# A change to a kernel

A Trainium2 kernel in Tile. Each change is traced through the code before it is run; then its result is given, and at the end why.

## The inputs

From the reference program:

~~~python
D_MODEL = 2048
BATCH = 1
SEQ = 256
DEPTH = 1
N_MEM = 256
RET_HEADS = 8
RET_QK_DIM = 128
RET_V_DIM = 256
D_RET_QK = RET_HEADS * RET_QK_DIM
D_RET_V = RET_HEADS * RET_V_DIM
RET_CHUNK = 128
RNN_WIDTH = D_MODEL
RNN_BLOCKS = 16
RNN_BLOCK = RNN_WIDTH // RNN_BLOCKS
RNN_CONV = 4
RG_C = 8.0
XA_HEADS = 4
XA_HEAD_DIM = D_MODEL // XA_HEADS
D_FF = 5632
FFN_CONV = 3
ROPE_BASE = 10000.0
NORM_EPS = 1e-6
GN_EPS = 1e-5
MAX_POS_OFFSET = 1024
kernel_name = "hybrid_retention_rglru_gated_merge"
~~~

The reference program's inputs, by name, type and shape:

~~~text
x: float32 [1, 256, 2048]
mem: float32 [1, 256, 2048]
positions: int32 [1, 256]
norm_mix_w: float32 [1, 2048]
w_in: float32 [1, 2048, 14336]
ret_gn_w: float32 [1, 2048]
rnn_conv_w: float32 [1, 4, 2048]
rnn_conv_b: float32 [1, 2048]
rg_w_a: float32 [1, 16, 128, 128]
rg_b_a: float32 [1, 2048]
rg_w_x: float32 [1, 16, 128, 128]
rg_b_x: float32 [1, 2048]
rg_lambda: float32 [1, 2048]
w_proj_ret: float32 [1, 2048, 2048]
w_proj_rnn: float32 [1, 2048, 2048]
w_mix_out: float32 [1, 2048, 2048]
norm_xa_w: float32 [1, 2048]
norm_mem_w: float32 [1, 2048]
xa_w_q: float32 [1, 2048, 2048]
xa_w_k: float32 [1, 2048, 2048]
xa_w_v: float32 [1, 2048, 2048]
xa_w_o: float32 [1, 2048, 2048]
norm_ffn_w: float32 [1, 2048]
ffn_w_up: float32 [1, 2048, 11264]
ffn_conv_w: float32 [1, 3, 11264]
ffn_conv_b: float32 [1, 11264]
ffn_w_down: float32 [1, 5632, 2048]
final_norm_w: float32 [2048]
~~~

## The kernel

This version passes the check below. Parts that the changes do not touch are left out, as marked.

~~~python
from contextlib import ExitStack
import numpy as np
import concourse.bass as bass
import concourse.tile as tile
from concourse import mybir
from concourse._compat import with_exitstack
F32 = mybir.dt.float32
F32R = mybir.dt.float32r
I32 = mybir.dt.int32
AF = mybir.ActivationFunctionType
ALU = mybir.AluOpType
AX = mybir.AxisListType
P = 128
D = 2048
S = 256
NT = D // P
HEADS = 8
DK = 128
DV = 256
XH = 4
XD = D // XH
FF = 5632
NF = FF // P
BW = 512
KC = 4
KH = 2
RAW_BUFS = 3
PART_BUFS = 3
AHEAD = 2
WARM = 8
URGENT = 5
EPS = 1e-6
GN_EPS = 1e-5
FF_PARTS = [4, 4, 3]
O_Q, O_K, O_V, O_G = 0, 1024, 2048, 4096
O_XR, O_YR, O_GA, O_GB = 6144, 8192, 10240, 12288
C_ID, C_INVF, C_SIGN, C_DEC = 0, 128, 129, 130
C_WIDTH = 130 + HEADS * S
def constants():
# ... lines 40 to 46 left out
    c[:, C_SIGN] = np.where(np.arange(P) < half, 1.0, -1.0)
    rel = np.arange(S, dtype=np.float64)[None, :] - np.arange(P, dtype=np.float64)[:, None]
    for h in range(HEADS):
        lg = np.log1p(-(2.0 ** (-5.0 - h)))
        dec = np.where(rel >= 0, np.exp(lg * np.maximum(rel, 0.0)), 0.0) * DK**-0.5
        c[:, C_DEC + h * S : C_DEC + (h + 1) * S] = dec
    return c
def weight_plan():
    w0 = "w_in"
    plan = []
    for g in range(2):
        for c in (O_Q, O_K):
            plan += [(w0, 0, NT, c + g * BW), (w0, 0, NT, O_V + g * 1024 + (c == O_K) * BW)]
        plan += [(w0, 0, NT, O_G + g * 1024 + b * BW) for b in range(2)]
    for b in range(4):
        plan += [(w0, 0, NT, c + b * BW) for c in (O_XR, O_YR)]
    for c, w in ((O_GB, "w_proj_rnn"), (O_GA, "w_proj_ret")):
        for b in range(4):
            plan += [(w0, 0, NT, c + b * BW), (w, 0, NT, b * BW)]
    plan += [("w_mix_out", 0, NT, b * BW) for b in range(4)]
    plan += [(w, 0, NT, b * BW) for b in range(4) for w in ("xa_w_k", "xa_w_q")]
    plan += [(w, 0, NT, b * BW) for w in ("xa_w_v", "xa_w_o") for b in range(4)]
    b0 = 0
    for nb_ in FF_PARTS:
        for b in range(b0, b0 + nb_):
            plan += [("ffn_w_up", 0, NT, c + b * BW) for c in (0, FF)]
        plan += [("ffn_w_down", b0 * BW, 4 * nb_, b * BW) for b in range(4)]
        b0 += nb_
    return plan
def weight_stream(inputs):
    out = []
    for name, row, nk, c in weight_plan():
        w = np.asarray(inputs[name])[0]
        for k in range(0, nk, KC):
            r = row + k * P
            out.append(w[r : r + KC * P, c : c + BW].reshape(KC, P, BW).transpose(1, 0, 2))
    return np.ascontiguousarray(np.stack(out))
@with_exitstack
def hybrid_layer(
    ctx: ExitStack,
    tc: tile.TileContext,
    x: bass.AP,
    mem: bass.AP,
    positions: bass.AP,
    rg_w_a: bass.AP,
    rg_w_x: bass.AP,
    final_norm_w: bass.AP,
    wall: bass.AP,
    consts: bass.AP,
    x_t: bass.AP,
# ... lines 97 to 99 left out
):
    nc = tc.nc
    act, dve, pe, pool, sp = nc.scalar, nc.vector, nc.tensor, nc.gpsimd, nc.sync
    cp = ctx.enter_context(tc.tile_pool(name="cp", bufs=1))
    wp = ctx.enter_context(tc.tile_pool(name="wp", bufs=2))
    bp = ctx.enter_context(tc.tile_pool(name="bp", bufs=27))
    tp = ctx.enter_context(tc.tile_pool(name="tp", bufs=10))
    sp_ = ctx.enter_context(tc.tile_pool(name="sp", bufs=2))
    pm = ctx.enter_context(tc.tile_pool(name="pm", bufs=3, space=bass.MemoryType.PSUM))
    px = ctx.enter_context(tc.tile_pool(name="px", bufs=2, space=bass.MemoryType.PSUM))
    count = [0]
    def nm(s):
        count[0] += 1
        return f"{s}_{count[0]}"
    def big(shape, dt=F32, s="b"):
        return bp.tile(shape, dt, tag="big", name=nm(s))
    def tmp(s="t"):
        return tp.tile([P, 2, S], F32, tag="tmp", name=nm(s))
    def acc():
        return pm.tile([P, 2, BW], F32, tag="acc", name=nm("acc"))
    def small(shape=(P, 2, S)):
        return px.tile(list(shape), F32, tag="sm", name=nm("sm"))
    def load_rows(src, c, cs=slice(0, BW), t=None):
        if t is None:
            t = big([P, 2, BW], s="nat")
        rows = src[0].rearrange("(t p) d -> p t d", p=P)
        sp.dma_start(out=t[:, :, cs], in_=rows[:, :, c * BW + cs.start : c * BW + cs.stop])
        return t
    NF2 = 2 * NF
    pa = cp.tile([P, P], F32, name="pa")
    pb = cp.tile([P, 80], F32, name="pb")
    pf = cp.tile([P, 4, NF2], F32, name="pf")
    act.dma_start(out=pa[:, 0:16], in_=by_feature[:, 0:16])
    cid = cp.tile([P, C_DEC], F32, name="cid")
# ... lines 134 to 136 left out
    ones = cp.tile([P, P], F32, name="ones")
    dve.memset(ones, 1.0)
    mhalf = cp.tile([P, 8], F32, name="mhalf")
    dve.memset(mhalf, -0.5)
    early = sp_.tile([P, 1], F32, tag="pt3", bufs=2, name="early")
    act.activation(early, ones[:, 0:1], AF.Identity, scale=ones[:, 1:2])
    warm = px.tile([P, 2, S], F32, tag="sm", name="warm")
    for _ in range(WARM):
        pe.matmul(warm[:, 0, 0:P], ones, ones, start=True, stop=True)
    plan = weight_plan()
    stream = [(row + k * P, c) for w, row, nk, c in plan for k in range(0, nk, KC)]
    assert len(stream) == wall.shape[0]
    ahead, taken, gemms = [], [0], [0]
    xin = []
    def load_x(n):
        while len(xin) < n:
            t = big([P, 2, BW], s="nat")
            rows = x[0].rearrange("(t p) d -> p t d", p=P)
            c = len(xin) * BW
            act.dma_start(out=t, in_=rows[:, :, c : c + BW])
            xin.append(t)
    def prefetch(n):
        while len(ahead) < n and taken[0] < len(stream):
            row, c = stream[taken[0]]
            src = wall[taken[0]]
            taken[0] += 1
            raw = wp.tile([P, KC, BW], F32, tag="raw", bufs=RAW_BUFS, name=nm("raw"))
            first = taken[0] == 1
            if taken[0] <= 4:
                xs.load(2 * taken[0] - 1)
            pieces = ((0, 1), (1, 2), (2, 4)) if first else ((0, 2), (2, 4)) if taken[0] <= 3 else ((0, 4),)
            for a, b in pieces:
                sp.dma_start(out=raw[:, a:b, :], in_=src[:, a:b, :])
                if first and a == 0:
                    sp.dma_start(out=xs.rest[0], in_=xs.rest[1])
                elif first and a == 1 or a == 0 and taken[0] <= 4:
                    xs.load(2 * taken[0])
            if taken[0] == 5:
                sp.dma_start(out=cid, in_=consts[:, 0:C_DEC])
                sp.dma_start(out=pa[:, 16:P], in_=by_feature[:, 16:P])
                sp.dma_start(out=pb, in_=by_feature[:, P : P + 80])
            if taken[0] == 7:
                sp.dma_start(out=pf.rearrange("p a n -> p (a n)"), in_=by_feature[:, P + 80 :])
            hi = wp.tile([P, KC, BW], F32R, tag="hi", bufs=PART_BUFS, name=nm("hi"))
            lo = wp.tile([P, KC, BW], F32R, tag="lo", bufs=PART_BUFS, name=nm("lo"))
            for a, b in pieces:
                if taken[0] <= 4:
                    xs[2 * (taken[0] - 1) + (b - 1) // KH]
                if first and b <= KH:
                    dve.tensor_copy(hi[:, a:b], raw[:, a:b])
                else:
                    act.copy(hi[:, a:b], raw[:, a:b])
                dve.tensor_tensor(
                    out=lo[:, a:b], in0=raw[:, a:b], in1=hi[:, a:b].bitcast(F32), op=ALU.subtract
                )
            parts = [(hi[:, k : k + KH], lo[:, k : k + KH]) for k in range(0, KC, KH)]
            ahead.append(((row, c), parts))
            if taken[0] >= 4:
                load_x(min(4, 2 * (taken[0] - 3)))
    pending, step = [], [0]
    def later(n, fn):
        pending.append((step[0] + n + 1, fn))
    def chunks(nk, w, row, c):
        w_, row_, nk_, c_ = plan[gemms[0]]
        assert (row_, nk_, c_) == (row, nk, c) and w_ == w, (gemms[0], row, nk, c)
        gemms[0] += 1
        for k in range(0, nk, KC):
            prefetch(1)
            (r_, c_), parts = ahead.pop(0)
            assert (r_, c_) == (row + k * P, c)
            prefetch(AHEAD)
            yield k, parts
            step[0] += 1
            due = [p for p in pending if p[0] <= step[0]]
            pending[:] = [p for p in pending if p[0] > step[0]]
            for _, fn in due:
                fn()
    def gemm_t(w, row, st, nk, col):
        accs = [acc(), acc()]
        first = gemms[0] == 0
        phase = 0
        for k0, parts in chunks(nk, w, row, col):
            last = k0 + KC >= nk
            tiles = [(kk, j) for j in range(2) for kk in range(KC)]
            if first and k0 == 0:
                runs = [[(t, pr, kk, j) for t in (0, 1)] for pr in range(2) for kk in range(KC) for j in range(2)]
            elif last:
                runs = [[(t, pr, kk, j) for kk, j in tiles] for pr in range(2) for t in (1 - pr, pr)]
            else:
                runs = [[(t, pr, kk, j) for pr in range(2) for kk, j in tiles] for t in (phase, 1 - phase)]
                phase = 1 - phase
            for i, run in enumerate(runs):
                for t, pr, kk, j in run:
                    k = k0 + kk
                    sx = st[k // 2][:, k % 2, :]
                    part = parts[kk // KH][t][:, kk % KH, (2 * pr + j) * P : (2 * pr + j + 1) * P]
                    a = accs[pr][:, j, :]
                    if t == 1:
                        a, sx = a[:, S:BW], sx[:, 0:S]
                    pe.matmul(
                        a, part, sx, start=k == 0 and t == 0, stop=k == nk - 1 and t == 0, skip_group_check=True
                    )
                if i + 1 == len(runs) // 2 and not last:
                    st[(k0 + KC) // 2 + 1]
        return accs
    def products_n(o, sx, hi, lo, tt, start, stop):
        h = sx[:, tt * P : (tt + 1) * P]
        l = sx[:, S + tt * P : S + (tt + 1) * P]
        pe.matmul(o, h, hi, start=start, stop=False)
        pe.matmul(o, l, hi, start=False, stop=False)
        pe.matmul(o, h, lo, start=False, stop=stop)
    def gemm_n(w, row, st, nk, col):
        a = acc()
        for k0, parts in chunks(nk, w, row, col):
            for tt in range(2):
                for kk in range(KC):
                    k = k0 + kk
                    hi, lo = (t[:, kk % KH, :] for t in parts[kk // KH])
                    products_n(a[:, tt, :], st[k // 2][:, k % 2, :], hi, lo, tt, k == 0, k == nk - 1)
        return a
    def product(o, l, r, start, stop):
        for i, (a, b) in enumerate(((l[0], r[0]), (l[0], r[1]), (l[1], r[0]))):
            pe.matmul(o, a, b, start=start and i == 0, stop=stop and i == 2, skip_group_check=True)
    def halves(t, j, cs=slice(0, S)):
        return t[:, j, cs], t[:, j, S + cs.start : S + cs.stop]
    def transposed(rows):
        for k in range(0, rows.shape[2], 2 * P):
            t = small()
            for j in range(2):
                for tt in range(2):
                    pe.transpose(
                        t[:, j, tt * P : (tt + 1) * P], rows[:, tt, k + j * P : k + (j + 1) * P], ident
                    )
            yield t
    def joined(a, s="j"):
        c = tmp("c")
        o = tmp(s)
        with tc.high_priority(URGENT):
            act.copy(c, a[:, :, S:BW])
            dve.tensor_tensor(out=o, in0=a[:, :, 0:S], in1=c, op=ALU.add)
        return o
    def split_pair(src, scale=None):
        t = big([P, 2, BW], F32R, s="s")
        if scale is None:
            act.copy(t[:, :, 0:S], src)
            dve.tensor_tensor(out=t[:, :, S:BW], in0=src, in1=t[:, :, 0:S].bitcast(F32), op=ALU.subtract)
        else:
            act.mul(t[:, :, 0:S], src, scale)
            dve.scalar_tensor_tensor(
                out=t[:, :, S:BW], in0=src, scalar=scale, in1=t[:, :, 0:S].bitcast(F32),
                op0=ALU.mult, op1=ALU.subtract,
            )
        return t
    def split_rows(a, r):
        hi, lo = (big([P, 2, BW], F32R, s="v") for _ in range(2))
        for tt in range(2):
            c = r[:, tt : tt + 1]
            act.mul(hi[:, tt, :], a[:, tt, :], c)
            dve.scalar_tensor_tensor(
                out=lo[:, tt, :], in0=a[:, tt, :], scalar=c, in1=hi[:, tt, :].bitcast(F32),
                op0=ALU.mult, op1=ALU.subtract,
            )
        return hi, lo
    def split_cols(src, wcol):
        t = big([P, 2, BW], F32R, s="s")
        for j in range(2):
            act.activation(t[:, j, 0:S], src[:, j, :], AF.Identity, scale=wcol(j))
            dve.scalar_tensor_tensor(
                out=t[:, j, S:BW], in0=src[:, j, :], scalar=wcol(j), in1=t[:, j, 0:S].bitcast(F32),
                op0=ALU.mult, op1=ALU.subtract,
            )
        return t
    half_rs0 = cp.tile([P, 2], F32, name="half_rs0")
    def col(t, base):
        return lambda i: t[:, base + i : base + i + 1]
    p_mix, p_cb = col(pa, 0), col(pa, 80)
    def p_cw(i, t):
        return pa[:, 16 + i * 16 + t : 17 + i * 16 + t]
    p_xa, p_mem, p_ffn = (col(pb, b) for b in (32, 48, 64))
    def spread_tokens(r):
        diag = tmp("diag")
        bc = small((P, S))
        for tt in range(2):
            dve.tensor_scalar_mul(diag[:, 0, tt * P : (tt + 1) * P], ident, r[:, tt : tt + 1])
            pe.matmul(
                bc[:, tt * P : (tt + 1) * P], ones, diag[:, 0, tt * P : (tt + 1) * P], start=True, stop=True
            )
        act.copy(rsb, bc)
    def rsqrt_small(ap, n, scale, eps):
        v = sp_.tile([P, n], F32, tag="rv", bufs=4, name=nm("rv"))
        dve.tensor_scalar(out=v, in0=ap, scalar1=scale, scalar2=eps, op0=ALU.mult, op1=ALU.add)
        o = sp_.tile([P, n], F32, tag="ro", bufs=5, name=nm("ro"))
        pool.tensor_tensor(out=o, in0=v, in1=mhalf[:, 0:n], op=ALU.pow)
        return o
    class Pairs(list):
        def __init__(self, src, wcol):
            self.src, self.wcol, self.raw = src, wcol, []
        def load(self, n):
            while len(self.raw) < n:
                k2 = len(self.raw)
                t = tmp("xt")
                src = self.src[:, 2 * k2 : 2 * k2 + 2, :]
                if k2 == 0 and self is xs:
                    sp.dma_start(out=t[:, 0, :], in_=src[:, 0, :])
                    self.rest = (t[:, 1, :], src[:, 1, :])
                else:
                    sp.dma_start(out=t, in_=src)
                self.raw.append(t)
        def __getitem__(self, i):
            while len(self) <= i:
                k2 = len(self)
                self.load(min(NT // 2, k2 + 2))
                self.append(split_cols(self.raw[k2], lambda j: self.wcol(2 * k2 + j)))
            return list.__getitem__(self, i)
    xs = Pairs(x_t, p_mix)
    qjoin = [joined(t, "q") for t in gemm_t("w_in", 0, xs, NT, O_Q)]
    posi = big([P, S], I32, s="posi")
    sp.dma_start(out=posi, in_=positions[0].partition_broadcast(P))
    def rms(rows, pin=False):
        ss = sp_.tile([P, 2, 4], F32, tag="ss0", name=nm("ss"))
        for c in range(4):
            for tt in range(2):
                junk = tp.tile([P, BW], F32, tag="tmp", name=nm("junk"))
                i = act.activation(junk, rows[c][:, tt, :], AF.Square, accum_out=ss[:, tt, c : c + 1])
                if pin:
                    tc.keep_in_program_order(i)
        var = sp_.tile([P, 2], F32, tag="var", name=nm("var"))
        dve.tensor_reduce(out=var, in_=ss, axis=AX.X, op=ALU.add)
        return rsqrt_small(var, 2, 1.0 / D, EPS)
    rs0 = rms(xin, pin=True)
    dve.tensor_scalar_mul(half_rs0, rs0, 0.5)
    rsb = cp.tile([P, S], F32, name="rsb")
    rsb2 = rsb[:, None, :].to_broadcast([P, 2, S])
    def scaled(a, s):
        z = joined(a, s)
        dve.tensor_tensor(out=z, in0=z, in1=rsb2, op=ALU.mult)
        return z
    half_gn = pb[:, 16:32]
    dve.tensor_scalar_mul(half_gn, half_gn, 0.5)
    cos = cp.tile([P, S], F32, name="cos")
    sin = cp.tile([P, S], F32, name="sin")
    TWO_PI = 2.0 * np.pi
# ... lines 379 to 381 left out
    MAGIC = 12582912.0
# ... lines 383 to 403 left out
        for pr in range(2):
# ... lines 405 to 415 left out
    ret = []
    def finish_head(g, hh, raw):
        for t in transposed(raw):
            ret.append(split_cols(t, lambda j: half_gn[:, g * 8 + hh * 2 + j : g * 8 + hh * 2 + j + 1]))
    def retain(g, qr, kr, vs, dec, gates):
        stats = sp_.tile([P, 8, 2], F32, tag="mv", name=nm("mv"))
        raws = []
        def scores(hh):
# ... lines 424 to 428 left out
            pr_ = tp.tile([P, 384], F32, tag="pret", bufs=2, name=nm("pret"))
            dve.tensor_tensor(out=pr_[:, 0:S], in0=sc[:, 0:S], in1=dec[:, hh, :], op=ALU.mult)
            dve.tensor_tensor(out=pr_[:, S:384], in0=sc[:, S:384], in1=dec[:, hh, 0:P], op=ALU.mult)
            phi, plo = (tp.tile([P, 384], F32R, tag="tmp", name=nm("ps")) for _ in range(2))
# ... lines 433 to 435 left out
        def values(hh, phi, plo):
# ... lines 437 to 443 left out
            bn = sp_.tile([P, 2, 6], F32, tag="bn", name=nm("bn"))
# ... lines 445 to 495 left out
    def sm16(s):
        return cp.tile([P, 16], F32, name=s)
# ... lines 498 to 500 left out
    act.activation(l_z, l_abs, AF.Exp, scale=-1.0)
# ... lines 502 to 518 left out
    rnn = []
    def recur(b, rgw, xr, gl):
        aa, tt_, ti = big([P, 4, S], s="aa"), big([P, 4, S], s="tt"), big([P, 4, S], s="ti")
        for j in range(4):
            t = 4 * b + j
            c1 = slice(t, t + 1)
            gp = small()
            for i in range(2):
                pe.matmul(gp[:, i, :], rgw[:, i, j, :], xr[:, j, :], start=True, stop=True)
            tr = tp.tile([P, S], F32, tag="tr", bufs=2, name=nm("tr"))
            act.activation(tr, gp[:, 0, :], AF.Tanh, scale=0.5, bias=half_ba[:, c1])
            act.activation(ti[:, j, :], gp[:, 1, :], AF.Tanh, scale=0.5, bias=half_bx[:, c1])
            act.activation(aa[:, j, :], tr, AF.Exp, scale=neg_half_c[:, c1], bias=neg_half_c[:, c1])
            act.activation(tt_[:, j, :], tr, AF.Tanh, scale=half_c[:, c1], bias=half_c[:, c1])
        for pr in range(2):
            cs = slice(2 * pr, 2 * pr + 2)
            a2 = tmp("a2")
            dve.tensor_tensor(out=a2, in0=aa[:, cs, :], in1=aa[:, cs, :], op=ALU.mult)
            dve.scalar_tensor_tensor(
                out=tt_[:, cs, :], in0=a2, scalar=1.0, in1=tt_[:, cs, :], op0=ALU.add, op1=ALU.mult
            )
        act.activation(tt_, tt_, AF.Sqrt, scale=0.25)
        dve.scalar_tensor_tensor(out=ti, in0=ti, scalar=1.0, in1=xr, op0=ALU.add, op1=ALU.mult)
        dve.tensor_tensor(out=ti, in0=ti, in1=tt_, op=ALU.mult)
        for j in range(4):
            dve.tensor_tensor_scan(
                out=xr[:, j, :], data0=aa[:, j, :], data1=ti[:, j, :], initial=0.0, op0=ALU.mult, op1=ALU.add
            )
        for pr in range(2):
            o = tmp("rn")
            cs = slice(2 * pr, 2 * pr + 2)
            dve.tensor_tensor(out=o, in0=xr[:, cs, :], in1=gl[:, cs, :], op=ALU.mult)
            rnn.append(split_pair(o, 0.5))
    for b in range(4):
        rgw = big([P, 2, 4, P], s="rgw")
        for i, src in enumerate((rg_w_a, rg_w_x)):
            sp.dma_start(out=rgw[:, i], in_=src[0, 4 * b : 4 * b + 4].rearrange("g i j -> i g j"))
        xr = big([P, 4, S], s="xr")
        for pr, a in enumerate(gemm_t("w_in", 0, xs, NT, O_XR + b * BW)):
            z = scaled(a, "xz")
            for j in range(2):
                t = 4 * b + 2 * pr + j
                y = xr[:, 2 * pr + j, :]
                act.activation(y, z[:, j, :], AF.Identity, scale=p_cw(3, t), bias=p_cb(t))
                for s in range(1, 4):
                    dve.scalar_tensor_tensor(
# ... lines 565 to 567 left out
        gl = big([P, 4, S], s="gl")
        for pr, a in enumerate(gemm_t("w_in", 0, xs, NT, O_YR + b * BW)):
            y = scaled(a, "yz")
            y2, th = tmp("y2"), tmp("yt")
            act.activation(y2, y, AF.Square)
            dve.tensor_scalar(out=y2, in0=y2, scalar1=0.044715 * K0, scalar2=K0, op0=ALU.mult, op1=ALU.add)
            dve.tensor_tensor(out=y2, in0=y2, in1=y, op=ALU.mult)
            act.activation(th, y2, AF.Tanh)
            dve.scalar_tensor_tensor(
                out=gl[:, 2 * pr : 2 * pr + 2, :], in0=th, scalar=1.0, in1=y, op0=ALU.add, op1=ALU.mult
            )
        later(0, lambda a=(b, rgw, xr, gl): recur(*a))
    def gated(c0, w, st, b, o):
        a = gemm_n("w_in", 0, xs, NT, c0 + b * BW)
        t = tp.tile([P, 2, BW], F32, tag="sig", bufs=2, name=nm("sig"))
        for tt in range(2):
            act.activation(t[:, tt, :], a[:, tt, :], AF.Tanh, scale=half_rs0[:, tt : tt + 1])
        z = gemm_n(w, 0, st, NT, b * BW)
        dve.scalar_tensor_tensor(out=o, in0=t, scalar=1.0, in1=z, op0=ALU.add, op1=ALU.mult)
        return o
    merged = []
    def turn_merged(m, pr):
        for t in transposed(m[:, :, pr * S : (pr + 1) * S]):
            merged.append(split_pair(t, 0.5))
    mb = [gated(O_GB, "w_proj_rnn", rnn, b, big([P, 2, BW], s="mb")) for b in range(4)]
    for b in range(4):
        m = gated(O_GA, "w_proj_ret", ret, b, big([P, 2, BW], s="m"))
        dve.tensor_add(m, m, mb[b])
        for pr in range(2):
            later(pr, lambda m=m, pr=pr: turn_merged(m, pr))
    hrow = [load_rows(x, c) for c in range(4)]
    mnat = [load_rows(mem, c) for c in range(4)]
    ms = Pairs(mem_t, p_mem)
    def residual(w, st, out, wcol, steps=None):
        ss = sp_.tile([P, 2, 4], F32, tag="ss0", name=nm("ss"))
        for b in range(4):
            if steps:
                steps(b)
            h = hrow[b]
            dve.tensor_add(h, h, gemm_n(w, 0, st, NT, b * BW))
            squares(h, ss, b)
            for pr in range(2):
                later(pr, lambda b=b, pr=pr: turn(b, pr, out, wcol))
        return ss
    def turn(b, pr, out, wcol):
        for t in transposed(hrow[b][:, :, pr * S : (pr + 1) * S]):
            out.append(split_cols(t, lambda j: wcol(4 * b + 2 * pr + j)))
    def squares(y, ss, i):
        for tt in range(2):
            square(y[:, tt, :], ss[:, tt, i : i + 1])
    def square(y, o):
        junk = tp.tile([P, BW], F32, tag="tmp", name=nm("junk"))
        act.activation(junk[:, 0 : y.shape[1]], y, AF.Square, accum_out=o)
    def rstd_rows(ss):
        var = sp_.tile([P, 2], F32, tag="var", name=nm("var"))
        dve.tensor_reduce(out=var, in_=ss, axis=AX.X, op=ALU.add)
        return rsqrt_small(var, 2, 1.0 / D, EPS)
    rsms = []
    def memory_steps(b):
        if b == 1:
            rsms.append(rms(mnat))
            later(3, lambda: spread_tokens(rsms[0]))
        if b == 3:
            ms.load(2)
            later(0, lambda: ms[0])
            later(1, lambda: ms[1])
    h1s = []
    ss1 = residual("w_mix_out", merged, h1s, p_xa, memory_steps)
    lscale = sp_.tile([P, 2], F32, tag="ls", name="lscale")
    dve.tensor_scalar_mul(lscale, rstd_rows(ss1), float(XD**-0.5))
    pTs, done = [], [0]
    def softmax(q, k):
        lg = small()
        for tt in range(2):
            for i in range(4):
                product(
                    lg[:, tt, :], halves(q[i // 2], i % 2, slice(tt * P, (tt + 1) * P)),
                    halves(k[i // 2], i % 2), i == 0, i == 3,
                )
        mx, nb, sm, rsm = (sp_.tile([P, 2], F32, tag=f"sx{i}", name=nm("sx")) for i in range(4))
        dve.tensor_reduce(out=mx, in_=lg, axis=AX.X, op=ALU.max)
        dve.scalar_tensor_tensor(out=nb, in0=mx, scalar=-1.0, in1=lscale, op0=ALU.mult, op1=ALU.mult)
        pr_ = tmp("prob")
        for tt in range(2):
            c1 = slice(tt, tt + 1)
            act.activation(
                pr_[:, tt, :], lg[:, tt, :], AF.Exp, scale=lscale[:, c1], bias=nb[:, c1], accum_out=sm[:, c1]
            )
        dve.reciprocal(rsm, sm)
        for tt in range(2):
            dve.tensor_scalar_mul(pr_[:, tt, :], pr_[:, tt, :], rsm[:, tt : tt + 1])
        later(1, lambda: transpose_probs(pr_))
    def transpose_probs(pr_):
        t = small()
        for kt in range(2):
            for tt in range(2):
                pe.transpose(t[:, kt, tt * P : (tt + 1) * P], pr_[:, tt, kt * P : (kt + 1) * P], ident)
        if done[0] == len(pTs):
            two = tp.tile([P, 2, BW], F32, tag="sig", bufs=2, name=nm("pT"))
            pTs.extend(two[:, i, :].rearrange("p (k s) -> p k s", s=S) for i in range(2))
        pT = pTs[done[0]]
        done[0] += 1
        act.copy(pT, t)
    for b in range(XH):
        ks = []
        for a in gemm_t("xa_w_k", 0, ms, NT, b * BW):
            z = joined(a, "kz")
            dve.tensor_tensor(out=z, in0=z, in1=rsb2, op=ALU.mult)
            ks.append(split_pair(z))
        qs = [split_pair(joined(a, "qz")) for a in gemm_t("xa_w_q", 0, h1s, NT, b * BW)]
        later(0, lambda a=(qs, ks): softmax(*a))
    osp = []
    def attend(b, v):
        phi, plo = (tp.tile([P, 2, S], F32R, tag="tmp", name=nm("ps")) for _ in range(2))
        act.copy(phi, pTs[b])
        dve.tensor_tensor(out=plo, in0=pTs[b], in1=phi.bitcast(F32), op=ALU.subtract)
        for pr in range(2):
            o = small()
            for j in range(2):
                cs = slice((2 * pr + j) * P, (2 * pr + j + 1) * P)
                for kt in range(2):
                    product(
                        o[:, j, :], [t[:, kt, cs] for t in v], (phi[:, kt, :], plo[:, kt, :]), kt == 0, kt == 1
                    )
            oc = tmp("oc")
            act.copy(oc, o)
            osp.append(split_pair(oc))
    for b in range(XH):
        v = split_rows(gemm_n("xa_w_v", 0, ms, NT, b * BW), rsms[0])
        later(0, lambda b=b, v=v: attend(b, v))
    h2s = []
    ss2 = residual("xa_w_o", osp, h2s, p_ffn)
    rs2 = rstd_rows(ss2)
    later(1, lambda: spread_tokens(rs2))
    def conv_up(c0, b, dst):
        for pr, a in enumerate(gemm_t("ffn_w_up", 0, h2s, NT, c0 + b * BW)):
            z = scaled(a, "uz")
            for j in range(2):
                t = c0 // P + 4 * b + 2 * pr + j
                y = dst[:, 2 * pr + j, :]
                act.activation(y, z[:, j, :], AF.Identity, scale=pf[:, 2, t : t + 1], bias=pf[:, 3, t : t + 1])
                for s in range(1, 3):
                    dve.scalar_tensor_tensor(
                        out=y[:, s:S], in0=z[:, j, 0 : S - s], scalar=pf[:, 2 - s, t : t + 1], in1=y[:, s:S],
                        op0=ALU.mult, op1=ALU.add,
                    )
    def down(b0, hid, b, final):
        n = len(hid) * 2
        h = hrow[b]
        if not final or b < 3:
            a = gemm_n("ffn_w_down", b0 * BW, hid, n, b * BW)
            dve.tensor_add(h, h, a)
            if final:
                finish(b)
            return
        accs = [acc(), acc()]
        parts = [p for _, ps in chunks(n, "ffn_w_down", b0 * BW, b * BW) for p in ps]
        for tt in range(2):
            for c in range(2):
                cs = slice(c * S, (c + 1) * S)
                for k in range(n):
                    hi, lo = (t[:, k % KH, cs] for t in parts[k // KH])
                    products_n(accs[c][:, tt, 0:S], hid[k // 2][:, k % 2, :], hi, lo, tt, k == 0, k == n - 1)
                y = h[:, tt, cs]
                dve.tensor_add(y, y, accs[c][:, tt, 0:S])
                junk = tp.tile([P, S], F32, tag="tr", bufs=2, name=nm("junk"))
                dve.scalar_tensor_tensor(
                    out=junk, in0=y, scalar=1.0, in1=y, op0=ALU.mult, op1=ALU.mult,
                    accum_out=ss3[:, tt, b + c : b + c + 1],
                )
            part = sp_.tile([P, 1], F32, tag="pt3", bufs=2, name=nm("pt3"))
            dve.tensor_reduce(out=part, in_=ss3[:, tt, 0:4], axis=AX.X, op=ALU.add)
            dve.tensor_scalar(out=part, in0=part, scalar1=1.0 / D, scalar2=EPS, op0=ALU.mult, op1=ALU.add)
            r = rsqrt_small(ss3[:, tt, 4:5], 1, 1.0 / D, part)
            for c in (1, 0, 3, 2):
                y = hrow[c][:, tt, :]
                if c == 3:
                    dve.scalar_tensor_tensor(
                        out=y, in0=y, scalar=r, in1=wfin[1][:, 1, :], op0=ALU.mult, op1=ALU.mult
                    )
                elif c == 1:
                    dve.tensor_scalar_mul(y, y, r)
                else:
                    act.mul(y, y, r)
                queue = act if c == 2 else sp
                queue.dma_start(out=out[0, tt * P : (tt + 1) * P, c * BW : (c + 1) * BW], in_=y)
    ss3 = sp_.tile([P, 2, 5], F32, tag="ss3", bufs=1, name="ss3")
    def finish(b):
        for tt in range(2):
            y = hrow[b][:, tt, :]
            square(y, ss3[:, tt, b : b + 1])
            dve.tensor_tensor(out=y, in0=y, in1=wfin[b // 2][:, b % 2, :], op=ALU.mult)
    b0 = 0
    for part, nb_ in enumerate(FF_PARTS):
        final = part == len(FF_PARTS) - 1
        hid = []
        for b in range(b0, b0 + nb_):
            gt, vl = big([P, 4, S], s="fg"), big([P, 4, S], s="fv")
            conv_up(0, b, gt)
            conv_up(FF, b, vl)
            for pr in range(2):
                cs = slice(2 * pr, 2 * pr + 2)
                th, o = tmp("ft"), tmp("fo")
                act.activation(th, gt[:, cs, :], AF.Tanh, scale=0.5)
                dve.scalar_tensor_tensor(out=o, in0=th, scalar=1.0, in1=gt[:, cs, :], op0=ALU.add, op1=ALU.mult)
                dve.tensor_tensor(out=o, in0=o, in1=vl[:, cs, :], op=ALU.mult)
                hid.append(split_pair(o, 0.5))
        if final:
            wfin = []
            for i in range(2):
                t = big([P, 2, BW], s="wf")
                sp.dma_start(
                    out=t.rearrange("p a n -> p (a n)"),
                    in_=final_norm_w[i * 1024 : (i + 1) * 1024].partition_broadcast(P),
                )
                wfin.append(t)
        for b in range(4):
            down(b0, hid, b, final)
        b0 += nb_
_INS = [
    "x", "mem", "positions", "rg_w_a", "rg_w_x", "final_norm_w",
]
_BY_FEATURE = [
# ... lines 791 to 793 left out
def kernel(**inputs):
    import concourse.bacc as bacc
    from concourse.bass_utils import run_bass_kernel_spmd
    nc = bacc.Bacc("TRN2", target_bir_lowering=False, num_devices=1, dynamic_dma_scratch_size=1024)
    arrays, args = {}, []
    given = {name: np.ascontiguousarray(inputs[name]) for name in _INS}
# ... lines 800 to 806 left out
    for name, a in given.items():
        arrays[f"in_{name}"] = a
        args.append(
            nc.dram_tensor(f"in_{name}", a.shape, mybir.dt.from_np(a.dtype), kind="ExternalInput").ap()
        )
    args.append(nc.dram_tensor("out_0", (1, S, D), F32, kind="ExternalOutput").ap())
# ... lines 813 to 817 left out
~~~

## The check

Each version is built for the chip and then run in the instruction-level simulator with its race detector on. The run must end, and the outputs must be finite and agree with the reference within bounds. A version can fail by a data race, a semaphore race, a deadlock, NaN or inf, wrong values, a read of memory that it has not written, or a refusal by the build. The simulator fills memory that was never written with NaN and refuses most reads of bytes that still belong to an earlier tile. Tile gives a tile its slot at its first write; tiles of one tag take their slots in the order in which the code first writes them, while other ready work may be reordered; a deadlock over slots is found when the kernel is built. The race detector takes semaphore waits and drains, with what follows from them, as order. Queue order serves between TensorE's matmuls and transposes, except in the row-tile case below; on another engine it does not order a compute instruction's write after an earlier compute instruction's read, whatever the distance. It also counts as data races, when nothing orders them, two engines on one PSUM bank and 32-partition quadrant, reads included; two matmuls from different row tiles of one tiling mode into one bank and quadrant; and two Pool instructions in which different Q7 cores both read or both write the same 16 partitions, the cores being counted from each operand's start partition. A wait on an engine's compute instruction covers its earlier compute instructions. Most reads of SBUF or PSUM bytes last written under another tensor's name are refused, padding included.

## Change 1, to the kernel above

~~~diff
--- before.py
+++ after.py
@@ -58,28 +58,67 @@
         for c in (O_Q, O_K):
             plan += [(w0, 0, NT, c + g * BW), (w0, 0, NT, O_V + g * 1024 + (c == O_K) * BW)]
         plan += [(w0, 0, NT, O_G + g * 1024 + b * BW) for b in range(2)]
-    for b in range(4):
-        plan += [(w0, 0, NT, c + b * BW) for c in (O_XR, O_YR)]
-    for c, w in ((O_GB, "w_proj_rnn"), (O_GA, "w_proj_ret")):
-        for b in range(4):
-            plan += [(w0, 0, NT, c + b * BW), (w, 0, NT, b * BW)]
-    plan += [("w_mix_out", 0, NT, b * BW) for b in range(4)]
+    recurrent = [[(w0, 0, NT, c + b * BW) for c in (O_XR, O_YR)] for b in range(4)]
+    merge = [
+        [e for b in range(4) for e in ((w0, 0, NT, c + b * BW), (w, 0, NT, b * BW))]
+        for c, w in ((O_GA, "w_proj_ret"), (O_GB, "w_proj_rnn"))
+    ]
+    plan += sum(recurrent[:1] + merge[:1] + recurrent[1:] + merge[1:], [])
+    plan += residual_plan("w_mix_out")
     plan += [(w, 0, NT, b * BW) for b in range(4) for w in ("xa_w_k", "xa_w_q")]
-    plan += [(w, 0, NT, b * BW) for w in ("xa_w_v", "xa_w_o") for b in range(4)]
+    plan += [("xa_w_v", 0, NT, b * BW) for b in range(4)]
+    plan += residual_plan("xa_w_o")
     b0 = 0
     for nb_ in FF_PARTS:
         for b in range(b0, b0 + nb_):
             plan += [("ffn_w_up", 0, NT, c + b * BW) for c in (0, FF)]
-        plan += [("ffn_w_down", b0 * BW, 4 * nb_, b * BW) for b in range(4)]
+        if nb_ == 4:
+            plan += [("ffn_w_down", b0 * BW, NT, b * BW, (b + 1) * BW) for b in (0, 2)]
+        else:
+            plan += [("ffn_w_down", b0 * BW, 4 * nb_, b * BW) for b in range(4)]
         b0 += nb_
     return plan
+def residual_plan(w):
+    return [(w, 0, NT, 0, BW)] + [(w, 0, NT, b * BW) for b in (2, 3)]
+PAIR_UNITS = [
+    ("p", None, (1, 8)),
+    ("q1", "A", ("new", 0, 0)),
+    ("p", None, (1, 12)),
+    ("q3", "B", ("new", 1, 1)),
+    ("q5", "A", ("add", 0, 1)),
+    ("p", None, (0, 8)),
+    ("q6", "A", ("sum",)),
+    ("p", None, (0, 12)),
+    ("q7", "B", ("add", 0, 1)),
+    ("q2", None, ("new", 1, 0)),
+    ("q4", "A", ("add", 1, 0)),
+]
+def entry_units(e):
+    w, row, nk, cols = e[0], e[1], e[2], e[3:]
+    if len(cols) == 1:
+        return [("p", None, "new", (w, tuple(row + (k + i) * P for i in range(KC)), cols[0])) for k in range(0, nk, KC)]
+    out = []
+    for kind, slot, a in PAIR_UNITS:
+        if kind == "p":
+            out.append((kind, slot, "new", (w, tuple(row + (a[1] + i) * P for i in range(KC)), cols[a[0]])))
+        elif a[0] == "sum":
+            out.append((kind, slot, "sum", None))
+        else:
+            out.append((kind, slot, a[0], (w, tuple(row + (2 * i + a[1]) * P for i in range(KC)), cols[a[2]])))
+    return out
+def weight_units():
+    units, index = [], {}
+    for e in weight_plan():
+        for kind, slot, op, piece in entry_units(e):
+            if piece is not None:
+                index.setdefault(piece, len(index))
+            units.append((kind, slot, op, index.get(piece)))
+    return units, list(index)
 def weight_stream(inputs):
     out = []
-    for name, row, nk, c in weight_plan():
+    for name, rows, c in weight_units()[1]:
         w = np.asarray(inputs[name])[0]
-        for k in range(0, nk, KC):
-            r = row + k * P
-            out.append(w[r : r + KC * P, c : c + BW].reshape(KC, P, BW).transpose(1, 0, 2))
+        out.append(np.stack([w[r : r + P, c : c + BW] for r in rows], axis=1))
     return np.ascontiguousarray(np.stack(out))
 @with_exitstack
 def hybrid_layer(
@@ -102,7 +141,7 @@
     act, dve, pe, pool, sp = nc.scalar, nc.vector, nc.tensor, nc.gpsimd, nc.sync
     cp = ctx.enter_context(tc.tile_pool(name="cp", bufs=1))
     wp = ctx.enter_context(tc.tile_pool(name="wp", bufs=2))
-    bp = ctx.enter_context(tc.tile_pool(name="bp", bufs=27))
+    bp = ctx.enter_context(tc.tile_pool(name="bp", bufs=25))
     tp = ctx.enter_context(tc.tile_pool(name="tp", bufs=10))
     sp_ = ctx.enter_context(tc.tile_pool(name="sp", bufs=2))
     pm = ctx.enter_context(tc.tile_pool(name="pm", bufs=3, space=bass.MemoryType.PSUM))
@@ -144,8 +183,9 @@
     for _ in range(WARM):
         pe.matmul(warm[:, 0, 0:P], ones, ones, start=True, stop=True)
     plan = weight_plan()
-    stream = [(row + k * P, c) for w, row, nk, c in plan for k in range(0, nk, KC)]
-    assert len(stream) == wall.shape[0]
+    stream, pieces_ = weight_units()
+    assert len(pieces_) == wall.shape[0]
+    held = {}
     ahead, taken, gemms = [], [0], [0]
     xin = []
     def load_x(n):
@@ -157,16 +197,28 @@
             xin.append(t)
     def prefetch(n):
         while len(ahead) < n and taken[0] < len(stream):
-            row, c = stream[taken[0]]
-            src = wall[taken[0]]
+            kind, slot, op, i = stream[taken[0]]
+            src = None if i is None else wall[i]
             taken[0] += 1
-            raw = wp.tile([P, KC, BW], F32, tag="raw", bufs=RAW_BUFS, name=nm("raw"))
             first = taken[0] == 1
+            if op == "new":
+                raw = wp.tile(
+                    [P, KC, BW], F32, tag="held" if slot else "raw", bufs=2 if slot else RAW_BUFS, name=nm("raw")
+                )
+                if slot:
+                    held[slot] = raw
+            else:
+                raw = held[slot]
             if taken[0] <= 4:
                 xs.load(2 * taken[0] - 1)
             pieces = ((0, 1), (1, 2), (2, 4)) if first else ((0, 2), (2, 4)) if taken[0] <= 3 else ((0, 4),)
             for a, b in pieces:
-                sp.dma_start(out=raw[:, a:b, :], in_=src[:, a:b, :])
+                if op == "new":
+                    sp.dma_start(out=raw[:, a:b, :], in_=src[:, a:b, :])
+                elif op == "add":
+                    pool.dma_start(out=raw, in_=src, accum_op=ALU.add)
+                else:
+                    dve.tensor_tensor(out=raw, in0=raw, in1=held["B"], op=ALU.add)
                 if first and a == 0:
                     sp.dma_start(out=xs.rest[0], in_=xs.rest[1])
                 elif first and a == 1 or a == 0 and taken[0] <= 4:
@@ -190,27 +242,28 @@
                     out=lo[:, a:b], in0=raw[:, a:b], in1=hi[:, a:b].bitcast(F32), op=ALU.subtract
                 )
             parts = [(hi[:, k : k + KH], lo[:, k : k + KH]) for k in range(0, KC, KH)]
-            ahead.append(((row, c), parts))
+            ahead.append((kind, parts))
             if taken[0] >= 4:
                 load_x(min(4, 2 * (taken[0] - 3)))
     pending, step = [], [0]
     def later(n, fn):
         pending.append((step[0] + n + 1, fn))
-    def chunks(nk, w, row, c):
-        w_, row_, nk_, c_ = plan[gemms[0]]
-        assert (row_, nk_, c_) == (row, nk, c) and w_ == w, (gemms[0], row, nk, c)
+    def units(*e):
+        assert plan[gemms[0]] == e, (gemms[0], plan[gemms[0]], e)
         gemms[0] += 1
-        for k in range(0, nk, KC):
+        for _ in entry_units(e):
             prefetch(1)
-            (r_, c_), parts = ahead.pop(0)
-            assert (r_, c_) == (row + k * P, c)
+            kind, parts = ahead.pop(0)
             prefetch(AHEAD)
-            yield k, parts
+            yield kind, parts
             step[0] += 1
             due = [p for p in pending if p[0] <= step[0]]
             pending[:] = [p for p in pending if p[0] > step[0]]
             for _, fn in due:
                 fn()
+    def chunks(nk, w, row, c):
+        for i, (kind, parts) in enumerate(units(w, row, nk, c)):
+            yield i * KC, parts
     def gemm_t(w, row, st, nk, col):
         accs = [acc(), acc()]
         first = gemms[0] == 0
@@ -254,6 +307,71 @@
                     hi, lo = (t[:, kk % KH, :] for t in parts[kk // KH])
                     products_n(a[:, tt, :], st[k // 2][:, k % 2, :], hi, lo, tt, k == 0, k == nk - 1)
         return a
+    def pair_add(w, row, st, ss, c0, c1, h0, h1):
+        xz, yv, rw = acc(), acc(), acc()
+        x, z, y, v, r, u = (t[:, i, :] for t in (xz, yv, rw) for i in range(2))
+        where = {
+            "q1": (x, "a", 0, 0), "q2": (y, "a", 1, 0), "q3": (r, "s", 3, 0), "q4": (x, "a", 1, 1),
+            "q5": (z, "s", 0, 0), "q6": (x, "s", 1, 0), "q7": (x, "s", 2, 0),
+        }
+        begun, plain = set(), 0
+        def run(o, key, ops, parts):
+            for kk, (h, l) in enumerate(ops):
+                hi, lo = (t[:, kk % KH, :] for t in parts[kk // KH])
+                pe.matmul(o, h, hi, start=key not in begun, stop=False, skip_group_check=True)
+                begun.add(key)
+                pe.matmul(o, l, hi, start=False, stop=False, skip_group_check=True)
+                pe.matmul(o, h, lo, start=False, stop=kk == KC - 1, skip_group_check=True)
+        def add(o, i, op=ALU.add):
+            dve.tensor_tensor(out=o, in0=o, in1=i, op=op)
+        for kind, parts in units(w, row, NT, c0, c1):
+            if kind == "p":
+                k0, (a, b), (ka, kb) = ((8, (r, u), "ru"), (12, (r, u), "ru"), (8, (y, v), "yv"), (12, (y, v), "yv"))[plain]
+                plain += 1
+                for tt, (o, key) in enumerate(((a, ka), (b, kb))):
+                    cs = slice(tt * P, (tt + 1) * P)
+                    run(o, key, [halves(st[(k0 + k) // 2], k % 2, cs) for k in range(KC)], parts)
+            else:
+                o, t, j, tt = where[kind]
+                if t == "a":
+                    ops = [halves(st[k], j, slice(tt * P, (tt + 1) * P)) for k in range(KC)]
+                else:
+                    ops = [(ss[k][:, 0, j * P : (j + 1) * P], ss[k][:, 1, j * P : (j + 1) * P]) for k in range(KC)]
+                key = {"q1": "x", "q4": "x", "q6": "x", "q7": "x", "q2": "y", "q3": "r", "q5": "z"}[kind]
+                run(o, key, ops, parts)
+            if kind == "q1":
+                add(h0[:, 0, :], x)
+            elif kind == "q3":
+                add(h1, rw)
+            elif kind == "q5":
+                add(h1, z[:, None, :].to_broadcast([P, 2, BW]))
+            elif kind == "q6":
+                add(h1[:, 0, :], x, ALU.subtract)
+            elif kind == "q7":
+                add(h1[:, 1, :], x, ALU.subtract)
+            elif kind == "q2":
+                add(h0, yv)
+            elif kind == "q4":
+                add(h0[:, 1, :], x)
+    def sums(src, scale=None):
+        t = big([P, 2, BW], F32R, s="ss")
+        m = tmp("sm")
+        f = m.rearrange("p a n -> p (a n)")
+        s1, s2, s3, s4 = (f[:, i * P : (i + 1) * P] for i in range(4))
+        a11, a21, a12, a22 = (src[:, j, i * P : (i + 1) * P] for j in range(2) for i in range(2))
+        dve.tensor_tensor(out=s1, in0=a21, in1=a22, op=ALU.subtract)
+        dve.tensor_tensor(out=s2, in0=s1, in1=a11, op=ALU.subtract)
+        dve.tensor_tensor(out=s3, in0=a11, in1=a21, op=ALU.subtract)
+        dve.tensor_tensor(out=s4, in0=a12, in1=s2, op=ALU.add)
+        if scale is None:
+            act.copy(t[:, 0, :], f)
+            dve.tensor_tensor(out=t[:, 1, :], in0=f, in1=t[:, 0, :].bitcast(F32), op=ALU.subtract)
+        else:
+            act.mul(t[:, 0, :], f, scale)
+            dve.scalar_tensor_tensor(
+                out=t[:, 1, :], in0=f, scalar=scale, in1=t[:, 0, :].bitcast(F32), op0=ALU.mult, op1=ALU.subtract
+            )
+        return t
     def product(o, l, r, start, stop):
         for i, (a, b) in enumerate(((l[0], r[0]), (l[0], r[1]), (l[1], r[0]))):
             pe.matmul(o, a, b, start=start and i == 0, stop=stop and i == 2, skip_group_check=True)
@@ -355,9 +473,10 @@
     def rms(rows, pin=False):
         ss = sp_.tile([P, 2, 4], F32, tag="ss0", name=nm("ss"))
         for c in range(4):
+            r = rows[c] if rows else load_rows(mem, c)
             for tt in range(2):
                 junk = tp.tile([P, BW], F32, tag="tmp", name=nm("junk"))
-                i = act.activation(junk, rows[c][:, tt, :], AF.Square, accum_out=ss[:, tt, c : c + 1])
+                i = act.activation(junk, r[:, tt, :], AF.Square, accum_out=ss[:, tt, c : c + 1])
                 if pin:
                     tc.keep_in_program_order(i)
         var = sp_.tile([P, 2], F32, tag="var", name=nm("var"))
@@ -549,7 +668,7 @@
             cs = slice(2 * pr, 2 * pr + 2)
             dve.tensor_tensor(out=o, in0=xr[:, cs, :], in1=gl[:, cs, :], op=ALU.mult)
             rnn.append(split_pair(o, 0.5))
-    for b in range(4):
+    def recurrent(b):
         rgw = big([P, 2, 4, P], s="rgw")
         for i, src in enumerate((rg_w_a, rg_w_x)):
             sp.dma_start(out=rgw[:, i], in_=src[0, 4 * b : 4 * b + 4].rearrange("g i j -> i g j"))
@@ -579,35 +698,47 @@
         later(0, lambda a=(b, rgw, xr, gl): recur(*a))
     def gated(c0, w, st, b, o):
         a = gemm_n("w_in", 0, xs, NT, c0 + b * BW)
-        t = tp.tile([P, 2, BW], F32, tag="sig", bufs=2, name=nm("sig"))
+        t = big([P, 2, BW], s="sig")
         for tt in range(2):
             act.activation(t[:, tt, :], a[:, tt, :], AF.Tanh, scale=half_rs0[:, tt : tt + 1])
         z = gemm_n(w, 0, st, NT, b * BW)
         dve.scalar_tensor_tensor(out=o, in0=t, scalar=1.0, in1=z, op0=ALU.add, op1=ALU.mult)
         return o
-    merged = []
+    merged, merged_sums = [], []
     def turn_merged(m, pr):
         for t in transposed(m[:, :, pr * S : (pr + 1) * S]):
-            merged.append(split_pair(t, 0.5))
-    mb = [gated(O_GB, "w_proj_rnn", rnn, b, big([P, 2, BW], s="mb")) for b in range(4)]
+            if len(merged) < KC:
+                c = tmp("mt")
+                act.mul(c, t, 0.5)
+                merged.append(split_pair(c))
+                merged_sums.append(sums(c))
+            else:
+                merged.append(split_pair(t, 0.5))
+    recurrent(0)
+    mb = [gated(O_GA, "w_proj_ret", ret, b, big([P, 2, BW], s="mb")) for b in range(4)]
+    for b in range(1, 4):
+        recurrent(b)
     for b in range(4):
-        m = gated(O_GA, "w_proj_ret", ret, b, big([P, 2, BW], s="m"))
+        m = gated(O_GB, "w_proj_rnn", rnn, b, big([P, 2, BW], s="m"))
         dve.tensor_add(m, m, mb[b])
         for pr in range(2):
             later(pr, lambda m=m, pr=pr: turn_merged(m, pr))
     hrow = [load_rows(x, c) for c in range(4)]
-    mnat = [load_rows(mem, c) for c in range(4)]
     ms = Pairs(mem_t, p_mem)
-    def residual(w, st, out, wcol, steps=None):
+    def residual(w, st, ssum, out, wcol, steps=None):
         ss = sp_.tile([P, 2, 4], F32, tag="ss0", name=nm("ss"))
-        for b in range(4):
+        for bs in ((0, 1), (2,), (3,)):
             if steps:
-                steps(b)
-            h = hrow[b]
-            dve.tensor_add(h, h, gemm_n(w, 0, st, NT, b * BW))
-            squares(h, ss, b)
-            for pr in range(2):
-                later(pr, lambda b=b, pr=pr: turn(b, pr, out, wcol))
+                steps(bs[0])
+            if len(bs) > 1:
+                pair_add(w, 0, st, ssum, 0, BW, hrow[0], hrow[1])
+            else:
+                h = hrow[bs[0]]
+                dve.tensor_add(h, h, gemm_n(w, 0, st, NT, bs[0] * BW))
+            for i, b in enumerate(bs):
+                squares(hrow[b], ss, b)
+                for pr in range(2):
+                    later(2 * i + pr, lambda b=b, pr=pr: turn(b, pr, out, wcol))
         return ss
     def turn(b, pr, out, wcol):
         for t in transposed(hrow[b][:, :, pr * S : (pr + 1) * S]):
@@ -624,15 +755,15 @@
         return rsqrt_small(var, 2, 1.0 / D, EPS)
     rsms = []
     def memory_steps(b):
-        if b == 1:
-            rsms.append(rms(mnat))
-            later(3, lambda: spread_tokens(rsms[0]))
+        if b == 0:
+            rsms.append(rms(None))
+            later(7, lambda: spread_tokens(rsms[0]))
         if b == 3:
             ms.load(2)
             later(0, lambda: ms[0])
             later(1, lambda: ms[1])
     h1s = []
-    ss1 = residual("w_mix_out", merged, h1s, p_xa, memory_steps)
+    ss1 = residual("w_mix_out", merged, merged_sums, h1s, p_xa, memory_steps)
     lscale = sp_.tile([P, 2], F32, tag="ls", name="lscale")
     dve.tensor_scalar_mul(lscale, rstd_rows(ss1), float(XD**-0.5))
     pTs, done = [], [0]
@@ -663,7 +794,7 @@
             for tt in range(2):
                 pe.transpose(t[:, kt, tt * P : (tt + 1) * P], pr_[:, tt, kt * P : (kt + 1) * P], ident)
         if done[0] == len(pTs):
-            two = tp.tile([P, 2, BW], F32, tag="sig", bufs=2, name=nm("pT"))
+            two = big([P, 2, BW], s="pT")
             pTs.extend(two[:, i, :].rearrange("p (k s) -> p k s", s=S) for i in range(2))
         pT = pTs[done[0]]
         done[0] += 1
@@ -676,7 +807,7 @@
             ks.append(split_pair(z))
         qs = [split_pair(joined(a, "qz")) for a in gemm_t("xa_w_q", 0, h1s, NT, b * BW)]
         later(0, lambda a=(qs, ks): softmax(*a))
-    osp = []
+    osp, osp_sums = [], []
     def attend(b, v):
         phi, plo = (tp.tile([P, 2, S], F32R, tag="tmp", name=nm("ps")) for _ in range(2))
         act.copy(phi, pTs[b])
@@ -692,11 +823,13 @@
             oc = tmp("oc")
             act.copy(oc, o)
             osp.append(split_pair(oc))
+            if len(osp_sums) < KC:
+                osp_sums.append(sums(oc))
     for b in range(XH):
         v = split_rows(gemm_n("xa_w_v", 0, ms, NT, b * BW), rsms[0])
         later(0, lambda b=b, v=v: attend(b, v))
     h2s = []
-    ss2 = residual("xa_w_o", osp, h2s, p_ffn)
+    ss2 = residual("xa_w_o", osp, osp_sums, h2s, p_ffn)
     rs2 = rstd_rows(ss2)
     later(1, lambda: spread_tokens(rs2))
     def conv_up(c0, b, dst):
@@ -760,7 +893,7 @@
     b0 = 0
     for part, nb_ in enumerate(FF_PARTS):
         final = part == len(FF_PARTS) - 1
-        hid = []
+        hid, hid_sums = [], []
         for b in range(b0, b0 + nb_):
             gt, vl = big([P, 4, S], s="fg"), big([P, 4, S], s="fv")
             conv_up(0, b, gt)
@@ -772,6 +905,8 @@
                 dve.scalar_tensor_tensor(out=o, in0=th, scalar=1.0, in1=gt[:, cs, :], op0=ALU.add, op1=ALU.mult)
                 dve.tensor_tensor(out=o, in0=o, in1=vl[:, cs, :], op=ALU.mult)
                 hid.append(split_pair(o, 0.5))
+                if nb_ == 4 and len(hid_sums) < KC:
+                    hid_sums.append(sums(o, 0.5))
         if final:
             wfin = []
             for i in range(2):
@@ -781,8 +916,12 @@
                     in_=final_norm_w[i * 1024 : (i + 1) * 1024].partition_broadcast(P),
                 )
                 wfin.append(t)
-        for b in range(4):
-            down(b0, hid, b, final)
+        if nb_ == 4:
+            for b in (0, 2):
+                pair_add("ffn_w_down", b0 * BW, hid, hid_sums, b * BW, (b + 1) * BW, hrow[b], hrow[b + 1])
+        else:
+            for b in range(4):
+                down(b0, hid, b, final)
         b0 += nb_
 _INS = [
     "x", "mem", "positions", "rg_w_a", "rg_w_x", "final_norm_w",
~~~

### Trace

1. Diff inventory.
 - `weight_plan`: the ret merge moves between recurrent block 0 and blocks 1 to 3, and the rnn merge comes last. `residual_plan` and two-column `ffn_w_down` entries appear.
 - `PAIR_UNITS`, `entry_units`, `weight_units`, `weight_stream`: new unit list with deduplicated pieces indexing `wall`.
 - `bp` 27 to 25 slots. New tag `held`, 2 slots of 8 KiB. Tag `sig` leaves `tp` in the printed users and becomes `big`.
 - `prefetch`: modes `new`, `add` (Pool accumulating DMA) and `sum` (Vector add).
 - `units` under `chunks`.
 - `pair_add`: three `acc` tiles, six banks.
 - `sums`: one `big`, one `tmp`.
 - `rms(None)` loads its own rows.
 - `recurrent(b)`, merge order, `turn_merged`, `residual`, `memory_steps`, `pT` in `big`, `osp_sums`, `hid_sums`, paired down projection.

2. Is the seven-product algebra right? Rows `row + (2*i + a[1])*P` make B11 even k-tiles at c0, B21 odd at c0, B12 even at c1, B22 odd at c1, over k-tiles 0 to 7. `sums` unpacks j outer, i inner: s1=A21-A22, s2=s1-A11, s3=A11-A21, s4=A12+s2. Slots: q1 A=B11; q3 B=B22; q5 A=B11+B12; q6 A+=B22; q7 B=B22+B12; q2 B21; q4 A+=B21.
 - h0[0]: Q1+Q2 = A11B11+A12B21.
 - h1[0]: Q3+Q5-(Q1+Q6). Expanding leaves A12B22+A11B12.
 - h1[1]: Q5-(Q1+Q6+Q7) leaves A21B12+A22B22.
 - h0[1]: Q1+Q6+Q7+Q4 leaves A21B11+A22B21.
 
 The plain units cover k-tiles 8 to 15: column 1 into r,u and column 0 into y,v, in the order of the `plain` table. `add(h1, rw)` comes after both column-1 units, and `add(h0, yv)` after both column-0 units. The values agree.

3. PSUM flags. Each of x,z,y,v,r,u is 512 fp32, exactly one bank. `start=key not in begun` sets the clear only on the bank's first matmul. x continues through q6, q7 and q4 with its bits set, since Vector reads do not change them; the Trainium skill's PSUM page permits a synchronised read mid-group. The reads at q1, q6 and q7 are ordered with the next x matmul by Tile's bank tracking. Each Vector add has only one PSUM input.

4. Are st entries present when indexed? For `merged`, unit 0 reads 4,5, unit 1 reads 0..3, unit 2 reads 6,7. `turn_merged` for b=3 is queued with n=0 and 1, so it runs after units 0 and 1. For `osp`, `attend(3)` runs after unit 0, and unit 2 needs 6,7. Sums are first read at unit 3 and come from the first four pairs. `hid` is complete beforehand. Residual turns 0..3 run over the four units of b=2, before turn(2,0), so append order holds. `spread_tokens` with n=7 fires after unit 8 of 11, after every recurrent `scaled` and before the first `kz`.

5. Accumulating DMA. `pool.dma_start(out=raw, in_=src, accum_op=ALU.add)` is fp32 to fp32 from the software queue, which is the only one allowed to accumulate per the Trainium skill's DMA page. Destination elements are named once. Both sides are [P, 4, 512], contiguous 8 KiB per partition, 128 runs, about 9 write descriptors per engine. `dynamic_dma_scratch_size=1024` holds 64 descriptors of 16 B per partition, if counted that way. The earlier `hi`/`lo` reads of the same tile and the later ones are tracked under one tile. The page's warning asks for a wait between an accumulate and any access to those bytes; Tile's dependency supplies it. The q6 read of `held["B"]` precedes q7's add in code, so B is still B22.

6. `held` slots. An entry writes A at q1 and B at q3. The second entry's A is first written after the first entry's q4 conversion in code, so its release depends on nothing later. All pair units come after the fourth, so pieces are ((0,4),) and `raw` is whole.

7. Space. Per partition: +16 KiB held, -8 KiB big, -8 KiB sig. Net is zero, provided no unseen line uses `sig`; the total cannot be formed from print.

8. Big slots, 25.
 - Recur(3): xs 8, mb 4, rnn 6, rgw/xr/gl/aa/tt/ti 6 = 24.
 - Ret merge: xs 8, ret 8, rnn 2, mb 4, sig 2 = 24.
 - FFN part 0, b=3: h2s 8, hrow 4, hid 7, sums 4, gt, vl = 25; the last hid is written after gt and vl are read.
 - Cross attention, qs of b=2: ms 8, h1s 8, hrow 4, pT 1, ks 2, qs 2 = 25. For b=3, h1s dies before qs.
 
 These fit.

9. Rnn merge, b=2: xs 8, rnn 8, mb 2, merged 2, sums 2, m1 = 23. turn pr=0 brings 25. At pr=1, m1 dies (24), merged[3] makes 25, sums[3] would be 26. Does this deadlock? sig of b=2 and m2 queue behind sums[3], so mb[2] cannot free. But the b=2 `w_proj_rnn` product and b=3's `w_in` product need only weights, xs or rnn, and accumulators. `acc` has three slots: a2, z2, a3. z1's accumulator is already free through m1. So a3 can be computed while sig waits, its matmuls release eight xs tiles, and sums[3] gets a slot. The transposes of m2 wait, but other ready TensorE work may be moved ahead. The weight tags `raw`, `hi` and `lo` involve no `big` slot. The wait resolves, though only by that reordering. The starting kernel's recur(3) counts 8+8+6+6 = 28 against 27 and resolves similarly, with `rgw` freed because its j=3 matmuls do not need `tt_`.

10. Names and plan checks. `plan[gemms[0]] == e` matches (w,0,NT,0,BW), the 12-tile last part, and the paired down columns. `ss0` has two slots: the memory statistic is written and reduced, then the residual one. `rsb` and `half_rs0` are written earlier. `f[:, i*P:(i+1)*P]` covers all 512 columns of `sm`. scores, values, retain and the other omitted blocks are unseen; their slot use under 25 is not guessed.

11. Weighing. No certain fault was found. The riskiest new access is sums[3] under 25 slots in the rnn merge, closed by `bufs=3` on `acc`, which lets b=3's `w_in` product finish and free xs. If it fails, a build-time slot deadlock is the likeliest form, then a refusal over space or the accumulating DMA. The forecast is a pass.

Verdict before the run: it passes the check (chance of passing: 72 in 100).

### Result

The version passed the check. It also gave the right result on a Trainium2 chip.

## Why change 1 passed

A near version deadlocked:

~~~text
DeadlockException: Deadlock detected!
Tile raw_1231_9006 (needed by I-9007, InstDMACopy from kernel.py::216) is waiting for a slot of tag 'held' of pool 'wp' (bufs=2); all of that tag's slots are held by raw_823_6105, raw_855_6218.
Tile tr_516_3656 (needed by I-3657, InstActivation from kernel.py::647) is waiting for a slot of tag 'tr' of pool 'tp' (bufs=2); all of that tag's slots are held by tr_512_3640, tr_514_3648.
[cut]
~~~

From that version to this one:

~~~diff
--- before.py
+++ after.py
@@ -59,9 +59,10 @@
             plan += [(w0, 0, NT, c + g * BW), (w0, 0, NT, O_V + g * 1024 + (c == O_K) * BW)]
         plan += [(w0, 0, NT, O_G + g * 1024 + b * BW) for b in range(2)]
-    for b in range(4):
-        plan += [(w0, 0, NT, c + b * BW) for c in (O_XR, O_YR)]
-    for c, w in ((O_GB, "w_proj_rnn"), (O_GA, "w_proj_ret")):
-        for b in range(4):
-            plan += [(w0, 0, NT, c + b * BW), (w, 0, NT, b * BW)]
+    recurrent = [[(w0, 0, NT, c + b * BW) for c in (O_XR, O_YR)] for b in range(4)]
+    merge = [
+        [e for b in range(4) for e in ((w0, 0, NT, c + b * BW), (w, 0, NT, b * BW))]
+        for c, w in ((O_GA, "w_proj_ret"), (O_GB, "w_proj_rnn"))
+    ]
+    plan += sum(recurrent[:1] + merge[:1] + recurrent[1:] + merge[1:], [])
     plan += residual_plan("w_mix_out")
     plan += [(w, 0, NT, b * BW) for b in range(4) for w in ("xa_w_k", "xa_w_q")]
@@ -668,5 +669,5 @@
             dve.tensor_tensor(out=o, in0=xr[:, cs, :], in1=gl[:, cs, :], op=ALU.mult)
             rnn.append(split_pair(o, 0.5))
-    for b in range(4):
+    def recurrent(b):
         rgw = big([P, 2, 4, P], s="rgw")
         for i, src in enumerate((rg_w_a, rg_w_x)):
@@ -714,7 +715,10 @@
             else:
                 merged.append(split_pair(t, 0.5))
-    mb = [gated(O_GB, "w_proj_rnn", rnn, b, big([P, 2, BW], s="mb")) for b in range(4)]
+    recurrent(0)
+    mb = [gated(O_GA, "w_proj_ret", ret, b, big([P, 2, BW], s="mb")) for b in range(4)]
+    for b in range(1, 4):
+        recurrent(b)
     for b in range(4):
-        m = gated(O_GA, "w_proj_ret", ret, b, big([P, 2, BW], s="m"))
+        m = gated(O_GB, "w_proj_rnn", rnn, b, big([P, 2, BW], s="m"))
         dve.tensor_add(m, m, mb[b])
         for pr in range(2):
~~~

The easiest place to break is the `big` tag, cut to `bufs=25`. The rule comes from the message and from Tile's slot order: a first write waits until a slot of its tag is free, and later tiles queue behind it.

In the near version all four recurrent blocks run before `w_proj_ret`, so the eight `ret` tiles stay live. `rgw` of block 3 is first written before `recur(2)` runs. That makes xs 8, ret 8, rnn 4, block 2's `rgw`, `xr`, `gl` and the next `rgw`: 24. `ti`, `aa` and `tt_` would make 27. Freeing block 2's `rgw` gives one slot, still one short, so `tt_` waits. `aa` and `tt_` both read `tr`, which has two slots, so two `tr` tiles stay held. This fits `tr_516_3656` waiting on `tr_512_3640` and `tr_514_3648`; block 2 is likely by the count, since the printed message names neither a block nor a `big` tile and is cut. The `held` wait looks like a later consequence.

Here `mb = [gated(O_GA, "w_proj_ret", ret, b, ...)]` runs right after `recurrent(0)`, so four `mb` tiles replace eight `ret`: 23 in `recur(2)` and 24 in `recur(3)`. The starting kernel kept the old order but had `bufs=27`, exactly the 27 of `recur(2)`; its 28 in `recur(3)` resolves because the j=3 matmuls free `rgw`.

The trace in hindsight. The forecast was right. Step 8 decided it: its count for `recur(3)`, xs 8, mb 4, rnn 6 and six work tiles, is 24 and holds only with the ret merge moved forward. Step 9 saw the old order's 28 but not that `recur(2)` in that order needs 27 against 25; step 11 ranked `sums[3]` above this place. The pass settles that `sums[3]` at 26 resolves, that space suffices, and that the accumulating DMA builds and gives right results, on the chip too. Step 9's reordering was an inference about the scheduler. Steps 7 and 10 left the omitted blocks uncounted.

To carry over. When a change cuts the slots of a shared tag or adds users to it, count the live tiles in each deferred function, including the next block's tiles written before it runs, and check which long-lived list an earlier consumer would release.
